# A change to a kernel

A Trainium2 kernel in Tile for eight cores. Each change is traced through the code before it is run; then its result is given, and at the end why.

## The inputs

From the reference program:

~~~python
D_MODEL = 1024
BATCH = 1
SEQ = 2048
DEPTH = 1
CHUNK = 64
N_MIXERS = 4
EXPAND = 2
D_INNER = EXPAND * D_MODEL
EPS = 1e-6
CONV_K = 31
FOX_HEAD_DIM = 128
FOX_HEADS = D_INNER // FOX_HEAD_DIM
QUERY_BLOCK = 128
GLA_HEADS = 4
GLA_KEY_DIM = D_INNER // 2
GLA_DK = GLA_KEY_DIM // GLA_HEADS
GLA_DV = D_INNER // GLA_HEADS
GLA_GATE_RANK = 16
GLA_GATE_NORM = 16.0
LRU_CONV_K = 4
LRU_BLOCKS = 16
LRU_BLOCK_W = D_INNER // LRU_BLOCKS
LRU_C = 8.0
kernel_name = "hybrid_interleaved_conv_fox_gla_rglru"
_drawn_inputs = setup_float32
def setup_float32(seed: int = 0) -> dict:
    key = jax.random.key(0)
    ks = iter(jax.random.split(key, 40))
    f32 = jnp.float32
    def nrm(shape, scale):
        return jax.random.normal(next(ks), shape, f32) * scale
    def gain(shape):
        return 1.0 + nrm(shape, 0.01)
    n0, n1, n2, n3 = _count(0), _count(1), _count(2), _count(3)
    E, D = D_INNER, D_MODEL
    a0 = jax.random.uniform(next(ks), (n3, E), f32, 0.9, 0.999)
    s = a0 ** (1.0 / LRU_C)
    lam = jnp.log(s) - jnp.log1p(-s)
    return {
        "x": nrm((BATCH, SEQ, D), 1.0),
        "norm_g": gain((DEPTH, D)),
        "final_g": gain((D,)),
        "conv_w_in": nrm((n0, D, 3 * E), D ** -0.5),
        "conv_w_dw": nrm((n0, CONV_K, E), CONV_K ** -0.5),
        "conv_b_dw": nrm((n0, E), 0.02),
        "conv_ln_g": gain((n0, E)),
        "conv_ln_b": nrm((n0, E), 0.02),
        "conv_w_out": nrm((n0, E, D), E ** -0.5),
        "fox_w_in": nrm((n1, D, 4 * E + FOX_HEADS), D ** -0.5),
        "fox_b_f": 2.0 + nrm((n1, FOX_HEADS), 0.5),
        "fox_w_out": nrm((n1, E, D), E ** -0.5),
        "gla_w_in": nrm((n2, D, 2 * GLA_KEY_DIM + 2 * E), D ** -0.5),
        "gla_w_g1": nrm((n2, D, GLA_GATE_RANK), D ** -0.5),
        "gla_w_g2": nrm((n2, GLA_GATE_RANK, GLA_KEY_DIM), GLA_GATE_RANK ** -0.5),
        "gla_b_g": nrm((n2, GLA_KEY_DIM), 0.02),
        "gla_gn_g": gain((n2, GLA_DV)),
        "gla_w_out": nrm((n2, E, D), E ** -0.5),
        "lru_w_in": nrm((n3, D, 2 * E), D ** -0.5),
        "lru_w_conv": nrm((n3, LRU_CONV_K, E), LRU_CONV_K ** -0.5),
        "lru_b_conv": nrm((n3, E), 0.02),
        "lru_w_a": nrm((n3, LRU_BLOCKS, LRU_BLOCK_W, LRU_BLOCK_W), LRU_BLOCK_W ** -0.5),
        "lru_b_a": nrm((n3, E), 0.02),
        "lru_w_x": nrm((n3, LRU_BLOCKS, LRU_BLOCK_W, LRU_BLOCK_W), LRU_BLOCK_W ** -0.5),
        "lru_b_x": nrm((n3, E), 0.02),
        "lru_lam": lam,
        "lru_w_out": nrm((n3, E, D), E ** -0.5),
    }
def setup_float32(seed=0):
    import zlib
    import numpy as np
    out = dict(_drawn_inputs(seed))
    spreads = {}
    factors = {'norm_g': 24.663,
     'final_g': 200.0,
     'conv_b_dw': 46.43,
     'conv_ln_g': 200.0,
     'conv_ln_b': 129.333}
    for name, (base, spread) in spreads.items():
        noise = np.random.default_rng([zlib.crc32(name.encode()), seed]).standard_normal(out[name].shape)
        drawn = base * np.exp(spread * noise) if base else spread * noise
        out[name] = __import__('jax').numpy.asarray(drawn.astype(out[name].dtype))
    for name, factor in factors.items():
        out[name] = (out[name] * factor).astype(out[name].dtype)
    return out
def setup_inputs():
    return {k: jnp.asarray(v).astype(jnp.bfloat16) for k, v in setup_float32(0).items()}
~~~

## The kernel

This version passes the check below.

~~~python
import concourse.bass as bass
import concourse.tile as tile
from concourse import mybir
from concourse.libnrt import ArmIdentity, CoreAddress, get_dma_mask_from_physical
from concourse.masks import make_identity
from concourse.replica_groups import logical_to_physical_core_id
F32 = mybir.dt.float32
BF16 = mybir.dt.bfloat16
ALU = mybir.AluOpType
ACT = mybir.ActivationFunctionType
GROUPS = [list(range(8))]
D = 1024
E = 2048
K = 31
EPS = 1e-6
def input_shard_spec():
    all8 = ("core_a", "core_b", "hbm")
    return {
        "conv_w_dw": (None, None, all8),
        "conv_b_dw": (None, all8),
    }
def kernel(tc: tile.TileContext, ins: dict, outs: list) -> None:
    nc = tc.nc
    x, w_in, w_out = ins["x"], ins["conv_w_in"], ins["conv_w_out"]
    w_dw, b_dw = ins["conv_w_dw"], ins["conv_b_dw"]
    out = outs[0]
    pid = nc.sync.partition_id()
    def after(dma, inst, why):
        tc.add_manual_dep(
            dma.ins, inst.ins.name,
            mybir.DependencyInfo(mybir.DependencyClass.Sync, mybir.DependencyReason.DATA), reason=why,
        )
    with (
        tc.tile_pool(name="const", bufs=1) as cp,
        tc.tile_pool(name="work", bufs=2) as wp,
        tc.tile_pool(name="ps_ab", bufs=3, space=bass.MemoryType.PSUM) as ps_ab,
        tc.tile_pool(name="ps_co", bufs=3, space=bass.MemoryType.PSUM) as ps_co,
        tc.tile_pool(name="ps_m", bufs=2, space=bass.MemoryType.PSUM) as ps_m,
    ):
        xo = cp.tile([128, 2, D], BF16, name="xo")
        for h in range(2):
            nc.sync.dma_start(out=xo[:, h, :], in_=x[0, bass.ds(pid * 128 + h * 1024, 128), :])
        gbr = cp.tile([32, 128], BF16, name="gbr")
        gnr = cp.tile([8, 128], BF16, name="gnr")
        nc.scalar.dma_start(out=gnr[:], in_=ins["norm_g"][0].rearrange("(a p) -> a p", p=128))
        w_in_k = w_in[0].rearrange("(k p) n -> p k n", p=128)
        w_out_k = w_out[0].rearrange("(k p) n -> p k n", p=128)
        wg = cp.tile([128, 8, E], BF16, name="wg")
        wab = cp.tile([128, 8, 2, 256], BF16, name="wab", tag="wab")
        wo = cp.tile([128, 16, D], BF16, name="wo")
        def load_wab(g):
            return nc.sync.dma_start(out=wab[:, :, g, :], in_=w_in_k[:, :, bass.ds(pid * 256 + g * E, 256)])
        def load_wg(lo, hi):
            return nc.sync.dma_start(out=wg[:, :, lo:hi], in_=w_in_k[:, :, 2 * E + lo : 2 * E + hi])
        load_wg(0, 256)
        load_wab(1)
        load_wg(256, 512)
        order = tc.manual_schedule(engines={mybir.EngineType.PE, mybir.EngineType.Pool})
        order.__enter__()
        head = tc.manual_schedule(engines={mybir.EngineType.DVE, mybir.EngineType.Activation})
        head.__enter__()
        mhalf = cp.tile([128, 1], F32, name="mhalf")
        nc.vector.memset(mhalf[:], -0.5)
        zw = wp.tile([128, 512], BF16, name="zw", tag="v")
        nc.vector.memset(zw[:], 0.0)
        ident = cp.tile([128, 128], BF16, name="ident")
        make_identity(nc, ident[:])
        tri = wp.tile([128, 128], BF16, name="tri", tag="t1", bufs=4)
        nc.gpsimd.memset(tri[:], 0.5)
        nc.gpsimd.affine_select(
            out=tri[:], in_=tri[:], compare_op=ALU.is_ge, fill=0.0, base=0, pattern=[[1, 128]], channel_multiplier=-1
        )
        onesb = cp.tile([128, 128], BF16, name="onesb")
        nc.vector.memset(onesb[:], 1.0)
        V = cp.tile([128, 64], BF16, name="V")
        nc.vector.memset(V[:], 0.0)
        warm = cp.tile([128, 1], F32, name="warm")
        nc.scalar.activation(warm[:], mhalf[:], ACT.Silu)
        wdw = cp.tile([32, 256], BF16, name="wdw")
        nc.scalar.dma_start(out=wdw[0:K, :], in_=w_dw[0])
        pw = ps_ab.tile([128, 512], F32, name="pw", tag="ab")
        def keep_warm(n):
            for i in range(n):
                nc.tensor.matmul(pw[:], lhsT=zw[:, 0:128], rhs=zw[:], start=True, stop=True)
        keep_warm(9)
        pgb = ps_m.tile([128, 8], BF16, name="pgb", tag="m")
        nc.tensor.transpose(pgb[:], gnr[:], ident[0:8, 0:8])
        gb = cp.tile([128, 40], F32, name="gb")
        keep_warm(9)
        W = cp.tile([128, 2, 64, 128], BF16, name="W")
        def zero_w(eng, i):
            return eng.memset(W[:, i // 4, (i % 4) * 16 : (i % 4) * 16 + 16, :].bitcast(F32), 0.0)
        for i in range(4):
            zero_w(nc.gpsimd, i)
        big = cp.tile([128, 4, 64], BF16, name="bigp")
        idq = ident[:].rearrange("p (c j) -> p c j", c=4)
        nc.vector.tensor_copy(big[:, :, 2:34], idq)
        nc.vector.tensor_copy(big[:, :, 34:64], idq[:, :, 0:30])
        nc.vector.tensor_copy(big[:, :, 0:2], idq[:, :, 30:32])
        pm = cp.tile([128, 32, 4, 32], BF16, name="pm", tag="vT")
        ba = big[:]
        nc.vector.tensor_copy(pm[:], bass.AP(ba.tensor, ba.offset + 1, [ba.ap[0], (1, 32), (64, 4), (1, 32)]))
        for i in range(4, 5):
            zero_w(nc.vector, i)
        def rstd_of(ms, add, tag):
            r = wp.tile([128, 1], F32, name="rs_" + tag, tag="rs_" + tag)
            ms2 = wp.tile([128, 1], F32, name="ms_" + tag, tag="ms_" + tag)
            nc.vector.tensor_scalar(ms2[:], ms, add, None, ALU.add)
            nc.gpsimd.tensor_tensor(out=r[:], in0=ms2[:], in1=mhalf[:], op=ALU.pow)
            return r
        def w_taps(blk):
            pes = []
            for q16 in range(2):
                pe = ps_co.tile([128, 16, 32], F32, name="pe", tag="co")
                pes.append(pe)
                for qq in range(16):
                    q = q16 * 16 + qq
                    nc.tensor.matmul(
                        pe[:, qq, :], lhsT=pm[:, 31 - q].rearrange("p c j -> p (c j)"),
                        rhs=V[:, blk * 32 : blk * 32 + 32], start=True, stop=True,
                    )
            return pes
        def w_fill(blk, pes):
            Em = wp.tile([128, 2, 32, 32], BF16, name="Em", tag="Em", bufs=1)
            for q16 in range(2):
                qs = slice(q16 * 16, q16 * 16 + 16)
                for m in range(2):
                    nc.vector.tensor_tensor(
                        out=Em[:, m, :, qs],
                        in0=pes[q16][:].rearrange("p q j -> p j q"),
                        in1=mask[:, m, qs].unsqueeze(1).to_broadcast([128, 32, 16]),
                        op=ALU.mult,
                    )
            for cg in range(4):
                ps = slice(cg * 32, cg * 32 + 32)
                dst = W[ps, :, blk * 32 : blk * 32 + 32, cg * 32 : cg * 32 + 32]
                if cg < 3:
                    nc.vector.tensor_copy(dst, Em[ps])
                else:
                    nc.scalar.activation(dst, Em[ps], ACT.Copy)
        hno = cp.tile([128, 2, 2, 8, 64], BF16, name="hno")
        hnb = [cp.tile([128, 2, 8, 512], BF16, name=f"hnb{h}", tag=f"hna{h}") for h in range(2)]
        hna = [[hnb[h][:, c] for c in range(2)] for h in range(2)]
        ya = [[cp.tile([128, 8, 128], BF16, name=f"ya{h}{b}") for b in range(2)] for h in range(2)]
        ys = [[cp.tile([128, 8, 128], BF16, name=f"ys{h}{b}", tag=f"ys{h}{b}") for b in range(2)] for h in range(2)]
        early = tc.collective(
            replica_groups=GROUPS,
            shared_outs=[t[:] for t in hnb] + [t[:] for p in ya for t in p],
            sems=8,
        )
        cc = early.__enter__()
        def send(i, dst, src, **pattern):
            inc = cc.remote_dma_broadcast_einops(dst, src, remote_sem=cc.sems[i], **pattern)
            cc.wait_inc(cc.sems[i], inc, acquire=[dst])
        rx = []
        def row_sums(h):
            sq = wp.tile([128, D], BF16, name="sq", tag="sq", bufs=1)
            ss = wp.tile([128, 2], F32, name="ss", tag="ss")
            nc.scalar.activation(
                sq[:, 0:512], xo[:, h, 0:512], ACT.Square, scale=1.0 / 32.0, accum_out=ss[:, 0:1]
            )
            nc.vector.scalar_tensor_tensor(
                sq[:, 512:1024], xo[:, h, 512:1024], 1.0 / D, xo[:, h, 512:1024], ALU.mult, ALU.mult,
                accum_out=ss[:, 1:2],
            )
            nc.vector.tensor_scalar(ss[:, 1:2], ss[:, 1:2], EPS, None, ALU.add)
            return ss
        ss0 = row_sums(0)
        rx.append(rstd_of(ss0[:, 0:1], ss0[:, 1:2], "x"))
        ss1 = row_sums(1)
        nc.scalar.dma_start(out=gbr[0:16, :], in_=ins["conv_ln_g"][0].rearrange("(a p) -> a p", p=128))
        nc.scalar.dma_start(out=gbr[16:32, :], in_=ins["conv_ln_b"][0].rearrange("(a p) -> a p", p=128))
        bbc = cp.tile([128, 256], BF16, name="bbc")
        nc.scalar.dma_start(out=bbc[:], in_=b_dw[0:1, :].to_broadcast([128, 256]))
        pts = []
        sg = cp.tile([128, 2, 2, 8, 128], BF16, name="sg")
        def gate(cb, hs):
            pg = ps_m.tile([128, 2, 128], F32, name="pg", tag="m")
            n = len(hs)
            for k in range(8):
                nc.tensor.matmul(
                    pg[:, 0:n, :], lhsT=wg[:, k, cb * 128 : cb * 128 + 128],
                    rhs=hno[:, hs[0] : hs[0] + n, :, k, :], start=(k == 0), stop=(k == 7),
                )
            nc.scalar.activation(sg[:, hs[0] : hs[0] + n, cb % 2, cb // 2, :], pg[:, 0:n, :], ACT.Silu)
        def scale_rows(h):
            hn = wp.tile([128, D], BF16, name="hn", tag="hn")
            nc.vector.tensor_scalar(hn[:], xo[:, h, :], rx[h][:], None, ALU.mult)
            pt = ps_m.tile([128, 8, 128], BF16, name="pt", tag="m")
            pts.append(pt)
            if h == 0:
                nc.vector.tensor_copy(gb[:, 32:40], pgb[:])
            for k in range(8):
                nc.tensor.transpose(pt[:, k, :], hn[:, k * 128 : (k + 1) * 128], ident[:])
        def share_rows(h):
            for c in range(2):
                cp_hn = nc.vector.tensor_tensor(
                    out=hno[:, h, c], in0=pts[h][:, :, c * 64 : c * 64 + 64],
                    in1=gb[:, 32:40].unsqueeze(2).to_broadcast([128, 8, 64]), op=ALU.mult,
                )
                send(h * 2 + c, hna[h][c], hno[:, h, c].rearrange("p k t -> p (k t)"), repeat="R p f -> S p R f")
                if h == 0 and c == 0:
                    after(load_wab(0), cp_hn, "first gather first")
        scale_rows(0)
        rx.append(rstd_of(ss1[:, 0:1], ss1[:, 1:2], "x"))
        keep_warm(5)
        share_rows(0)
        for cb in range(2):
            gate(cb, [0])
        scale_rows(1)
        mask = cp.tile([128, 2, 32], BF16, name="mask")
        for cg in range(4):
            ps = slice(cg * 32, cg * 32 + 32)
            nc.vector.tensor_copy(
                V[cg * 32 : cg * 32 + K, :].rearrange("k (b j) -> k b j", b=2),
                wdw[0:K, :].rearrange("k (b c j) -> k b c j", b=2, c=4)[:, :, cg, :],
            )
            nc.vector.tensor_copy(mask[ps, 0, :], tri[ps, cg * 32 : cg * 32 + 32])
        nc.vector.tensor_scalar(mask[:, 1, :], mask[:, 0, :], -1.0, 0.5, ALU.mult, ALU.add)
        pes0 = w_taps(0)
        share_rows(1)
        biasT = cp.tile([128, 2, 32], BF16, name="biasT")
        for cg in range(4):
            ps = slice(cg * 32, cg * 32 + 32)
            nc.vector.tensor_copy(biasT[ps], bbc[ps, :].rearrange("k (b c j) -> k b c j", b=2, c=4)[:, :, cg, :])
        identf = cp.tile([128, 128], F32, name="identf")
        nc.vector.tensor_copy(identf[:], ident[:])
        for cb in range(2, 4):
            gate(cb, [0])
        for cb in range(4):
            gate(cb, [1])
        pgb2 = ps_m.tile([128, 32], BF16, name="pgb2", tag="m")
        nc.tensor.transpose(pgb2[:], gbr[:], ident[0:32, 0:32])
        for i in range(5, 8):
            zero_w(nc.vector, i)
        w_fill(0, pes0)
        nc.vector.tensor_copy(gb[:, 0:32], pgb2[:])
        pid_v = nc.vector.partition_id()
        head.__exit__(None, None, None)
        vT = cp.tile([128, 2, 65, 32], BF16, name="vT", tag="vT")
        nc.vector.memset(vT[:, :, 0, :], 0.0)
        tanhs = []
        def ab(h, blk, c):
            hr = hna[h][c].rearrange("p r (k t) -> p k r t", k=8)
            pa = ps_ab.tile([128, 512], F32, name="pa", tag="ab")
            pb = ps_ab.tile([128, 512], F32, name="pb", tag="ab")
            for g, pp in ((1, pb), (0, pa)):
                for k in range(8):
                    nc.tensor.matmul(
                        pp[:], lhsT=wab[:, k, g, blk * 128 : blk * 128 + 128],
                        rhs=hr[:, k], start=(k == 0), stop=(k == 7),
                    )
            th = wp.tile([128, 512], F32, name="th", tag="th")
            tanhs.append(nc.scalar.activation(th[:], pb[:], ACT.Tanh, scale=0.5))
            v = wp.tile([128, 512], BF16, name="v", tag="v")
            nc.vector.scalar_tensor_tensor(v[:], th[:], 1.0, pa[:], ALU.add, ALU.mult)
            dst = vT[:, blk, 1 + h * 32 : 33 + h * 32, :].rearrange("p (r c i) j -> p r c (i j)", r=8, c=2)[:, :, c, :]
            nc.vector.transpose(dst, v[:].rearrange("p (r t) -> p r t", r=8))
        def conv(h, blk):
            yv = wp.tile([128, 32, 32], BF16, name="yv", tag="hn")
            for jh in range(2):
                pc = ps_co.tile([128, 16, 32], F32, name="pc", tag="co")
                for jj in range(16):
                    j = jh * 16 + jj
                    for m in range(2):
                        nc.tensor.matmul(
                            pc[:, jj, :], lhsT=W[:, m, blk * 32 + j, :],
                            rhs=vT[:, blk, h * 32 + 1 - m : h * 32 + 33 - m, j],
                            start=(m == 0), stop=(m == 1),
                        )
                nc.vector.tensor_tensor(
                    out=yv[:, :, jh * 16 : jh * 16 + 16].rearrange("p b j -> p j b"),
                    in0=pc[:],
                    in1=biasT[:, blk, jh * 16 : jh * 16 + 16].unsqueeze(2).to_broadcast([128, 16, 32]),
                    op=ALU.add,
                )
            nc.vector.transpose(ys[h][blk][:].rearrange("p s t -> p (s t)"), yv[:].rearrange("p b j -> p (b j)"))
            send(
                4 + h * 2 + blk, ya[h][blk][:].rearrange("p s t -> p (s t)"), ys[h][blk][:].rearrange("p s t -> p (s t)"),
                rearrange="R p (S f) -> S p (R f)", sizes={"f": 128},
            )
        z = [None, None]
        bc = [None, None]
        stat = [None, None]
        def sums(h):
            y = ya[h]
            pgm = ps_co.tile([128, 128], F32, name="pgm", tag="co")
            psm = ps_co.tile([128, 4], F32, name="psm", tag="co")
            for i in range(16):
                nc.tensor.matmul(
                    psm[:, 0:1], lhsT=y[i // 8][:, i % 8, :], rhs=onesb[:, 0:1], start=(i == 0), stop=(i == 15)
                )
            for i in range(16):
                yc = y[i // 8][:, i % 8, :]
                nc.tensor.matmul(pgm[:], lhsT=yc, rhs=yc, start=(i == 0), stop=(i == 15))
            dg = wp.tile([128, 128], F32, name="dg", tag="dg")
            st = wp.tile([128, 3], F32, name="st", tag="st")
            dm = wp.tile([128, 2, 128], BF16, name="dm", tag="dm")
            nc.vector.tensor_scalar(st[:, 0:1], psm[:, 0:1], 1.0 / E, None, ALU.mult)
            nc.vector.tensor_tensor(out=st[:, 1:2], in0=st[:, 0:1], in1=st[:, 0:1], op=ALU.mult)
            nc.vector.scalar_tensor_tensor(
                dg[:], pgm[:], 1.0 / E, identf[:], ALU.mult, ALU.mult, accum_out=st[:, 2:3]
            )
            ms = wp.tile([128, 1], F32, name="ms_y", tag="ms_y")
            nc.vector.tensor_scalar(ms[:], st[:, 2:3], st[:, 1:2], EPS, ALU.subtract, ALU.add)
            rs = wp.tile([128, 1], F32, name="rs_y", tag="rs_y")
            nc.gpsimd.tensor_tensor(out=rs[:], in0=ms[:], in1=mhalf[:], op=ALU.pow)
            nc.vector.tensor_scalar(dm[:, 0, :], identf[:], st[:, 0:1], None, ALU.mult)
            nc.vector.tensor_scalar(dm[:, 1, :], identf[:], rs[:], None, ALU.mult)
            stat[h] = dm
        def spread(h):
            dm = stat[h]
            pbc = ps_m.tile([128, 2, 128], F32, name="pbc", tag="m")
            b = wp.tile([128, 2, 128], BF16, name="bc", tag="bc")
            nc.tensor.matmul(pbc[:], lhsT=onesb[:], rhs=dm[:], start=True, stop=True)
            nc.vector.tensor_copy(b[:], pbc[:])
            bc[h] = b
        def normalise(h, qs):
            b = bc[h]
            if z[h] is None:
                z[h] = [cp.tile([128, 8, 128], BF16, name=f"z{h}{b}", tag=f"ys{h}{b}") for b in range(2)]
            for q in qs:
                rs = slice(q * 2, q * 2 + 2)
                for blk in range(2):
                    t1 = wp.tile([128, 2, 128], BF16, name="t1", tag="t1", bufs=4)
                    nc.vector.tensor_tensor(
                        out=t1[:], in0=ya[h][blk][:, rs, :], in1=b[:, 0:1, :].to_broadcast([128, 2, 128]),
                        op=ALU.subtract,
                    )
                    nc.vector.tensor_tensor(
                        out=t1[:], in0=t1[:], in1=b[:, 1:2, :].to_broadcast([128, 2, 128]), op=ALU.mult
                    )
                    t2 = wp.tile([128, 2, 128], BF16, name="t2", tag="t2", bufs=4)
                    for i in range(2):
                        cb = (q * 2 + i) * 2 + blk
                        nc.scalar.activation(
                            t2[:, i, :], t1[:, i, :], ACT.Silu, bias=gb[:, 16 + cb : 17 + cb], scale=gb[:, cb : cb + 1]
                        )
                    nc.vector.tensor_tensor(out=z[h][blk][:, rs, :], in0=t2[:], in1=sg[:, h, blk, rs, :], op=ALU.mult)
        po = [[None, None], [None, None]]
        pq = []
        def resid_quarters():
            po[1][0] = ps_co.tile([128, 512], F32, name="po", tag="co")
            nc.tensor.matmul(po[1][0][:], lhsT=ident[:], rhs=xo[:, 1, 0:512], start=True, stop=False)
            for i in range(2):
                pool, tag = ((ps_co, "co"), (ps_ab, "ab"))[i]
                t = pool.tile([128, 256], F32, name=f"pq{i}", tag=tag)
                nc.tensor.matmul(
                    t[:], lhsT=ident[:], rhs=xo[:, 1, 512 + i * 256 : 768 + i * 256], start=True, stop=False
                )
                pq.append(t)
        def proj_quarter(i):
            for cb in range(16):
                nc.tensor.matmul(
                    pq[i][:], lhsT=z[1][cb % 2][:, cb // 2, :], rhs=wo[:, cb, 512 + i * 256 : 768 + i * 256],
                    start=False, stop=(cb == 15),
                )
        def resid(h):
            for dh in range(2):
                pool, tag = (ps_ab, "ab") if h == 0 else (ps_co, "co")
                po[h][dh] = pool.tile([128, 512], F32, name="po", tag=tag)
                nc.tensor.matmul(
                    po[h][dh][:], lhsT=ident[:], rhs=xo[:, h, dh * 512 : dh * 512 + 512], start=True, stop=False
                )
        def proj(h, cbs, dhs):
            for cb in cbs:
                for dh in dhs:
                    nc.tensor.matmul(
                        po[h][dh][:], lhsT=z[h][cb % 2][:, cb // 2, :], rhs=wo[:, cb, dh * 512 : dh * 512 + 512],
                        start=False, stop=(cb == 15),
                    )
        fg = cp.tile([128, D], BF16, name="fg")
        arriving = {}
        for k in range(8):
            place = ArmIdentity(k, n=128)
            home = logical_to_physical_core_id(place.logical - place.logical % 8, 0)
            if place.pa.phys != home:
                arriving[place.logical % 8] = get_dma_mask_from_physical(place.pa.phys, home).bit_count()
        def to_root(dst, src, sem_of, waits, barrier=None):
            for arm in tc.SwitchCoreId([mybir.EngineType.Pool], n=128):
                rank = arm.logical % 8
                home = logical_to_physical_core_id(arm.logical - rank, arm.node_id_4)
                if rank:
                    to = CoreAddress.from_physical(home)
                    late.remote_dma(
                        dst(rank), src, remote_sem=late.sems[sem_of(rank)], pid=to.pnc, routing_id=to.rid,
                        dma_engine_mask=get_dma_mask_from_physical(arm.pa.phys, home),
                    )
                else:
                    if barrier is not None:
                        late.wait_entry_barrier(synchronizes=[barrier])
                    for sem, count, ap in waits:
                        late.wait_inc(late.sems[sem], count, acquire=[ap])
        def square_sum(h, dh, ss):
            sq = wp.tile([128, 512], BF16, name="sq2", tag="sq", bufs=1)
            nc.scalar.activation(sq[:], po[h][dh][:], ACT.Square, scale=1.0 / 32.0, accum_out=ss[:, dh : dh + 1])
        def rows_of(h):
            return out[0, h * 1024 : h * 1024 + 1024, :].rearrange("(r p) f -> p r f", p=128)
        def finish_first():
            of = [wp.tile([128, 512], F32, name=f"of{dh}", tag="th") for dh in range(2)]
            ss = wp.tile([128, 2], F32, name="ss2", tag="ss2")
            ob = wp.tile([128, D], BF16, name="ob", tag="hn")
            for dh in range(2):
                ds = slice(dh * 512, dh * 512 + 512)
                square_sum(0, dh, ss)
                nc.vector.tensor_tensor(out=of[dh][:], in0=po[0][dh][:], in1=fg[:, ds], op=ALU.mult)
                if dh == 0:
                    nc.vector.tensor_scalar(ss[:, 0:1], ss[:, 0:1], EPS, None, ALU.add)
            r = rstd_of(ss[:, 1:2], ss[:, 0:1], "o")
            for dh in range(2):
                nc.vector.tensor_scalar(ob[:, dh * 512 : dh * 512 + 512], of[dh][:], r[:], None, ALU.mult)
            return ob
        def deliver_first(ob):
            dst = og[0]
            to_root(
                lambda rank: dst[:, rank], ob[:], lambda rank: 0,
                [(0, sum(arriving.values()), dst[:])], barrier=dst[:],
            )
            with tc.If(pid == 0):
                nc.sync.dma_start(out=rows_of(0)[:, 0, :], in_=ob[:])
                nc.sync.dma_start(out=rows_of(0)[:, 1:8, :], in_=dst[:, 1:8, :])
        ob1f = cp.tile([128, D // 2 + 1], F32, name="ob1")
        ob1 = ob1f[:].bitcast(BF16)
        ss1o = cp.tile([128, 3], F32, name="ss1o")
        def finish_left():
            sq = wp.tile([128, 512], BF16, name="sq2", tag="sq", bufs=1)
            nc.scalar.activation(sq[:], po[1][0][:], ACT.Square, scale=1.0 / 32.0, accum_out=ss1o[:, 0:1])
            nc.vector.tensor_tensor(out=ob1[:, 0:512], in0=po[1][0][:], in1=fg[:, 0:512], op=ALU.mult)
            nc.vector.tensor_scalar(ss1o[:, 0:1], ss1o[:, 0:1], EPS, None, ALU.add)
            dst = og[1]
            to_root(lambda rank: dst[:, rank, 0:256], ob1f[:, 0:256], lambda rank: rank, [])
        def finish_right():
            of = [wp.tile([128, 256], F32, name=f"ofq{i}", tag="th") for i in range(2)]
            ms = wp.tile([128, 1], F32, name="ms_o", tag="ms_o")
            rcol = ob1f[:, 512:513]
            for i in range(2):
                sq = wp.tile([128, 256], BF16, name="sq2", tag="sq", bufs=1)
                nc.scalar.activation(sq[:], pq[i][:], ACT.Square, scale=1.0 / 32.0, accum_out=ss1o[:, 1 + i : 2 + i])
                if i == 0:
                    nc.vector.tensor_scalar(ss1o[:, 0:1], ss1o[:, 0:1], ss1o[:, 1:2], None, ALU.add)
                    nc.vector.tensor_tensor(
                        out=of[0][:], in0=pq[0][:], in1=fg[:, 512:768], op=ALU.mult
                    )
            nc.vector.tensor_scalar(ms[:], ss1o[:, 2:3], ss1o[:, 0:1], None, ALU.add)
            nc.gpsimd.tensor_tensor(out=rcol, in0=ms[:], in1=mhalf[:], op=ALU.pow)
            nc.vector.tensor_tensor(out=of[1][:], in0=pq[1][:], in1=fg[:, 768:1024], op=ALU.mult)
            nc.scalar.activation(ob1[:, 512:768], of[0][:], ACT.Copy, scale=rcol)
            nc.vector.tensor_scalar(ob1[:, 768:1024], of[1][:], rcol, None, ALU.mult)
            own = wp.tile([128, 512], BF16, name="own", tag="v")
            nc.vector.tensor_scalar(own[:], ob1[:, 0:512], rcol, None, ALU.mult)
            dst = og[1]
            to_root(
                lambda rank: dst[:, rank, 256:513], ob1f[:, 256:513], lambda rank: rank,
                [(rank, 2 * arriving[rank], dst[:, rank]) for rank in range(1, 8)],
            )
            rows = rows_of(1)
            for arm in tc.Switch({mybir.EngineType.SP: pid, mybir.EngineType.DVE: pid_v}, 8):
                if arm == 0:
                    nc.sync.dma_start(out=rows[:, 0, 0:512], in_=own[:])
                    nc.sync.dma_start(out=rows[:, 0, 512:1024], in_=ob1[:, 512:1024])
                    for rank in (1, 2, 4, 5, 6, 7, 3):
                        full = dst[:, rank]
                        half = full.bitcast(BF16)
                        nc.vector.tensor_scalar(half[:, 0:512], half[:, 0:512], full[:, 512:513], None, ALU.mult)
                        nc.sync.dma_start(out=rows[:, rank, :], in_=half[:, 0:D])
        ab(0, 0, 0)
        w_fill(1, w_taps(1))
        for lo, hi in ((512, 1024), (1024, 1536), (1536, 2048)):
            after(load_wg(lo, hi), tanhs[0], "gathers first")
        for c in range(4):
            after(
                nc.sync.dma_start(out=wo[:, c * 4 : (c + 1) * 4, :], in_=w_out_k[:, c * 4 : (c + 1) * 4, :]),
                tanhs[0], "gathers first",
            )
        after(
            nc.sync.dma_start(out=fg[:], in_=ins["final_g"][:].unsqueeze(0).to_broadcast([128, D])),
            tanhs[0], "gathers first",
        )
        ab(0, 1, 0)
        ab(0, 0, 1)
        ab(0, 1, 1)
        conv(0, 0)
        for cb in range(4, 8):
            gate(cb, [0])
        conv(0, 1)
        for cb in range(8, 16):
            gate(cb, [0])
        ab(1, 0, 0)
        sums(0)
        ab(1, 0, 1)
        spread(0)
        normalise(0, [0, 1])
        ab(1, 1, 0)
        conv(1, 0)
        normalise(0, [2, 3])
        ab(1, 1, 1)
        resid(0)
        proj(0, range(0, 4), [0, 1])
        conv(1, 1)
        proj(0, range(4, 16), [0, 1])
        with tc.manual_schedule(engines={mybir.EngineType.DVE, mybir.EngineType.Activation}):
            sums(1)
            ob0 = finish_first()
        for cb in range(4, 8):
            gate(cb, [1])
        spread(1)
        early.__exit__(None, None, None)
        og = [
            cp.tile([128, 8, D], BF16, name="og0", tag="hna0"),
            cp.tile([128, 8, D // 2 + 1], F32, name="og1", tag="hna1"),
        ]
        late_cm = tc.collective(replica_groups=GROUPS, shared_outs=[t[:] for t in og], sems=8)
        late = late_cm.__enter__()
        deliver_first(ob0)
        for cb in range(8, 16):
            gate(cb, [1])
        normalise(1, [0, 1, 2, 3])
        resid_quarters()
        proj(1, range(0, 16), [0])
        proj_quarter(0)
        proj_quarter(1)
        finish_left()
        with tc.manual_schedule(engines={mybir.EngineType.DVE, mybir.EngineType.Activation}):
            finish_right()
        late_cm.__exit__(None, None, None)
        order.__exit__(None, None, None)
~~~

## The check

Each version is built for the chip and then run in the instruction-level simulator with its race detector on. The run must end, and the outputs must be finite and agree with the reference within bounds. A version can fail by a data race, a semaphore race, a deadlock, NaN or inf, wrong values, a read of memory that it has not written, or a refusal by the build. The simulator fills memory that was never written with NaN and refuses most reads of bytes that still belong to an earlier tile. Tile gives a tile its slot at its first write; tiles of one tag take their slots in the order in which the code first writes them, while other ready work may be reordered; a deadlock over slots is found when the kernel is built. The race detector takes semaphore waits and drains, with what follows from them, as order. Queue order serves between TensorE's matmuls and transposes, except in the row-tile case below; on another engine it does not order a compute instruction's write after an earlier compute instruction's read, whatever the distance. It also counts as data races, when nothing orders them, two engines on one PSUM bank and 32-partition quadrant, reads included; two matmuls from different row tiles of one tiling mode into one bank and quadrant; and two Pool instructions in which different Q7 cores both read or both write the same 16 partitions, the cores being counted from each operand's start partition. A wait on an engine's compute instruction covers its earlier compute instructions. Most reads of SBUF or PSUM bytes last written under another tensor's name are refused, padding included.

## Change 1, to the kernel above

~~~diff
--- before.py
+++ after.py
@@ -65,7 +65,7 @@
         nc.vector.memset(zw[:], 0.0)
         ident = cp.tile([128, 128], BF16, name="ident")
         make_identity(nc, ident[:])
-        tri = wp.tile([128, 128], BF16, name="tri", tag="t1", bufs=4)
+        tri = cp.tile([128, 128], BF16, name="tri")
         nc.gpsimd.memset(tri[:], 0.5)
         nc.gpsimd.affine_select(
             out=tri[:], in_=tri[:], compare_op=ALU.is_ge, fill=0.0, base=0, pattern=[[1, 128]], channel_multiplier=-1
@@ -235,7 +235,6 @@
             zero_w(nc.vector, i)
         w_fill(0, pes0)
         nc.vector.tensor_copy(gb[:, 0:32], pgb2[:])
-        pid_v = nc.vector.partition_id()
         head.__exit__(None, None, None)
         vT = cp.tile([128, 2, 65, 32], BF16, name="vT", tag="vT")
         nc.vector.memset(vT[:, :, 0, :], 0.0)
@@ -282,7 +281,8 @@
         z = [None, None]
         bc = [None, None]
         stat = [None, None]
-        def sums(h):
+        CBS = [(half * 4 + i) * 2 + blk for half in range(2) for blk in range(2) for i in range(4)]
+        def sums(h, before=None, between=None):
             y = ya[h]
             pgm = ps_co.tile([128, 128], F32, name="pgm", tag="co")
             psm = ps_co.tile([128, 4], F32, name="psm", tag="co")
@@ -293,9 +293,11 @@
             for i in range(16):
                 yc = y[i // 8][:, i % 8, :]
                 nc.tensor.matmul(pgm[:], lhsT=yc, rhs=yc, start=(i == 0), stop=(i == 15))
-            dg = wp.tile([128, 128], F32, name="dg", tag="dg")
+            dg = wp.tile([128, 128], F32, name="dg", tag="dg", bufs=1)
+            if before is not None:
+                before()
             st = wp.tile([128, 3], F32, name="st", tag="st")
-            dm = wp.tile([128, 2, 128], BF16, name="dm", tag="dm")
+            dm = wp.tile([128, 2, 128], BF16, name="dm", tag="dm", bufs=1)
             nc.vector.tensor_scalar(st[:, 0:1], psm[:, 0:1], 1.0 / E, None, ALU.mult)
             nc.vector.tensor_tensor(out=st[:, 1:2], in0=st[:, 0:1], in1=st[:, 0:1], op=ALU.mult)
             nc.vector.scalar_tensor_tensor(
@@ -306,6 +308,8 @@
             rs = wp.tile([128, 1], F32, name="rs_y", tag="rs_y")
             nc.gpsimd.tensor_tensor(out=rs[:], in0=ms[:], in1=mhalf[:], op=ALU.pow)
             nc.vector.tensor_scalar(dm[:, 0, :], identf[:], st[:, 0:1], None, ALU.mult)
+            if between is not None:
+                between()
             nc.vector.tensor_scalar(dm[:, 1, :], identf[:], rs[:], None, ALU.mult)
             stat[h] = dm
         def spread(h):
@@ -315,28 +319,34 @@
             nc.tensor.matmul(pbc[:], lhsT=onesb[:], rhs=dm[:], start=True, stop=True)
             nc.vector.tensor_copy(b[:], pbc[:])
             bc[h] = b
-        def normalise(h, qs):
-            b = bc[h]
+        t1s = {}
+        def centre(h, ch, on_dve):
             if z[h] is None:
                 z[h] = [cp.tile([128, 8, 128], BF16, name=f"z{h}{b}", tag=f"ys{h}{b}") for b in range(2)]
-            for q in qs:
-                rs = slice(q * 2, q * 2 + 2)
-                for blk in range(2):
-                    t1 = wp.tile([128, 2, 128], BF16, name="t1", tag="t1", bufs=4)
-                    nc.vector.tensor_tensor(
-                        out=t1[:], in0=ya[h][blk][:, rs, :], in1=b[:, 0:1, :].to_broadcast([128, 2, 128]),
-                        op=ALU.subtract,
-                    )
-                    nc.vector.tensor_tensor(
-                        out=t1[:], in0=t1[:], in1=b[:, 1:2, :].to_broadcast([128, 2, 128]), op=ALU.mult
-                    )
-                    t2 = wp.tile([128, 2, 128], BF16, name="t2", tag="t2", bufs=4)
-                    for i in range(2):
-                        cb = (q * 2 + i) * 2 + blk
-                        nc.scalar.activation(
-                            t2[:, i, :], t1[:, i, :], ACT.Silu, bias=gb[:, 16 + cb : 17 + cb], scale=gb[:, cb : cb + 1]
-                        )
-                    nc.vector.tensor_tensor(out=z[h][blk][:, rs, :], in0=t2[:], in1=sg[:, h, blk, rs, :], op=ALU.mult)
+            blk, rs = ch % 2, slice((ch // 2) * 4, (ch // 2) * 4 + 4)
+            t1 = wp.tile([128, 4, 128], BF16, name="t1", tag="t1", bufs=3)
+            nc.vector.tensor_tensor(
+                out=t1[:], in0=ya[h][blk][:, rs, :], in1=bc[h][:, 0:1, :].to_broadcast([128, 4, 128]), op=ALU.subtract
+            )
+            nc.vector.tensor_tensor(
+                out=t1[:], in0=t1[:], in1=bc[h][:, 1:2, :].to_broadcast([128, 4, 128]), op=ALU.mult
+            )
+            t2 = wp.tile([128, 4, 128], BF16, name="t2", tag="t2", bufs=2)
+            for i in range(4):
+                cb = ((ch // 2) * 4 + i) * 2 + blk
+                gain, shift = gb[:, cb : cb + 1], gb[:, 16 + cb : 17 + cb]
+                if on_dve:
+                    nc.vector.tensor_scalar(t1[:, i, :], t1[:, i, :], gain, shift, ALU.mult, ALU.add)
+                else:
+                    nc.scalar.activation(t2[:, i, :], t1[:, i, :], ACT.Silu, bias=shift, scale=gain)
+            if on_dve:
+                nc.scalar.activation(t2[:], t1[:], ACT.Silu)
+            t1s[h, ch] = t2
+        def gated(h, ch):
+            blk, rs = ch % 2, slice((ch // 2) * 4, (ch // 2) * 4 + 4)
+            nc.vector.tensor_tensor(
+                out=z[h][blk][:, rs, :], in0=t1s[h, ch][:], in1=sg[:, h, blk, rs, :], op=ALU.mult
+            )
         po = [[None, None], [None, None]]
         pq = []
         def resid_quarters():
@@ -350,10 +360,10 @@
                 )
                 pq.append(t)
         def proj_quarter(i):
-            for cb in range(16):
+            for cb in CBS:
                 nc.tensor.matmul(
                     pq[i][:], lhsT=z[1][cb % 2][:, cb // 2, :], rhs=wo[:, cb, 512 + i * 256 : 768 + i * 256],
-                    start=False, stop=(cb == 15),
+                    start=False, stop=(cb == CBS[15]),
                 )
         def resid(h):
             for dh in range(2):
@@ -367,7 +377,7 @@
                 for dh in dhs:
                     nc.tensor.matmul(
                         po[h][dh][:], lhsT=z[h][cb % 2][:, cb // 2, :], rhs=wo[:, cb, dh * 512 : dh * 512 + 512],
-                        start=False, stop=(cb == 15),
+                        start=False, stop=(cb == CBS[15]),
                     )
         fg = cp.tile([128, D], BF16, name="fg")
         arriving = {}
@@ -396,19 +406,26 @@
             nc.scalar.activation(sq[:], po[h][dh][:], ACT.Square, scale=1.0 / 32.0, accum_out=ss[:, dh : dh + 1])
         def rows_of(h):
             return out[0, h * 1024 : h * 1024 + 1024, :].rearrange("(r p) f -> p r f", p=128)
-        def finish_first():
-            of = [wp.tile([128, 512], F32, name=f"of{dh}", tag="th") for dh in range(2)]
-            ss = wp.tile([128, 2], F32, name="ss2", tag="ss2")
+        first = {}
+        def first_half(dh):
+            if dh == 0:
+                first["of"] = [wp.tile([128, 512], F32, name=f"of{i}", tag="th") for i in range(2)]
+                first["ss"] = wp.tile([128, 2], F32, name="ss2", tag="ss2")
+            of, ss = first["of"], first["ss"]
+            square_sum(0, dh, ss)
+            nc.vector.tensor_tensor(
+                out=of[dh][:], in0=po[0][dh][:], in1=fg[:, dh * 512 : dh * 512 + 512], op=ALU.mult
+            )
+            if dh == 0:
+                nc.vector.tensor_scalar(ss[:, 0:1], ss[:, 0:1], EPS, None, ALU.add)
+            else:
+                first["r"] = rstd_of(ss[:, 1:2], ss[:, 0:1], "o")
+        def first_scale():
             ob = wp.tile([128, D], BF16, name="ob", tag="hn")
             for dh in range(2):
-                ds = slice(dh * 512, dh * 512 + 512)
-                square_sum(0, dh, ss)
-                nc.vector.tensor_tensor(out=of[dh][:], in0=po[0][dh][:], in1=fg[:, ds], op=ALU.mult)
-                if dh == 0:
-                    nc.vector.tensor_scalar(ss[:, 0:1], ss[:, 0:1], EPS, None, ALU.add)
-            r = rstd_of(ss[:, 1:2], ss[:, 0:1], "o")
-            for dh in range(2):
-                nc.vector.tensor_scalar(ob[:, dh * 512 : dh * 512 + 512], of[dh][:], r[:], None, ALU.mult)
+                nc.vector.tensor_scalar(
+                    ob[:, dh * 512 : dh * 512 + 512], first["of"][dh][:], first["r"][:], None, ALU.mult
+                )
             return ob
         def deliver_first(ob):
             dst = og[0]
@@ -454,15 +471,16 @@
                 [(rank, 2 * arriving[rank], dst[:, rank]) for rank in range(1, 8)],
             )
             rows = rows_of(1)
-            for arm in tc.Switch({mybir.EngineType.SP: pid, mybir.EngineType.DVE: pid_v}, 8):
-                if arm == 0:
-                    nc.sync.dma_start(out=rows[:, 0, 0:512], in_=own[:])
-                    nc.sync.dma_start(out=rows[:, 0, 512:1024], in_=ob1[:, 512:1024])
-                    for rank in (1, 2, 4, 5, 6, 7, 3):
-                        full = dst[:, rank]
-                        half = full.bitcast(BF16)
-                        nc.vector.tensor_scalar(half[:, 0:512], half[:, 0:512], full[:, 512:513], None, ALU.mult)
-                        nc.sync.dma_start(out=rows[:, rank, :], in_=half[:, 0:D])
+            turns = (1, 2, 4, 5, 6, 7, 3)
+            for rank in turns:
+                full = dst[:, rank]
+                half = full.bitcast(BF16)
+                nc.vector.tensor_scalar(half[:, 0:512], half[:, 0:512], full[:, 512:513], None, ALU.mult)
+            with tc.If(pid == 0):
+                nc.sync.dma_start(out=rows[:, 0, 0:512], in_=own[:])
+                nc.sync.dma_start(out=rows[:, 0, 512:1024], in_=ob1[:, 512:1024])
+                for rank in turns:
+                    nc.sync.dma_start(out=rows[:, rank, :], in_=dst[:, rank].bitcast(BF16)[:, 0:D])
         ab(0, 0, 0)
         w_fill(1, w_taps(1))
         for lo, hi in ((512, 1024), (1024, 1536), (1536, 2048)):
@@ -489,34 +507,48 @@
         sums(0)
         ab(1, 0, 1)
         spread(0)
-        normalise(0, [0, 1])
+        for ch in range(2):
+            centre(0, ch, False)
+            gated(0, ch)
         ab(1, 1, 0)
         conv(1, 0)
-        normalise(0, [2, 3])
+        for ch in range(2, 4):
+            centre(0, ch, False)
+            gated(0, ch)
         ab(1, 1, 1)
         resid(0)
-        proj(0, range(0, 4), [0, 1])
+        proj(0, CBS[0:4], [0, 1])
         conv(1, 1)
-        proj(0, range(4, 16), [0, 1])
-        with tc.manual_schedule(engines={mybir.EngineType.DVE, mybir.EngineType.Activation}):
-            sums(1)
-            ob0 = finish_first()
-        for cb in range(4, 8):
-            gate(cb, [1])
-        spread(1)
-        early.__exit__(None, None, None)
         og = [
             cp.tile([128, 8, D], BF16, name="og0", tag="hna0"),
             cp.tile([128, 8, D // 2 + 1], F32, name="og1", tag="hna1"),
         ]
+        nc.gpsimd.memset(og[1][:], 0.0)
+        proj(0, CBS[4:16], [0, 1])
+        dve = tc.manual_schedule(engines={mybir.EngineType.DVE})
+        dve.__enter__()
+        sums(1, before=lambda: first_half(0), between=lambda: first_half(1))
+        for cb in (4, 6, 5, 7):
+            gate(cb, [1])
+        spread(1)
+        centre(1, 0, True)
+        ob0 = first_scale()
+        early.__exit__(None, None, None)
         late_cm = tc.collective(replica_groups=GROUPS, shared_outs=[t[:] for t in og], sems=8)
         late = late_cm.__enter__()
         deliver_first(ob0)
-        for cb in range(8, 16):
+        centre(1, 1, False)
+        for cb in CBS[8:16]:
             gate(cb, [1])
-        normalise(1, [0, 1, 2, 3])
+        gated(1, 0)
+        centre(1, 2, True)
+        gated(1, 1)
+        centre(1, 3, True)
+        gated(1, 2)
+        gated(1, 3)
+        dve.__exit__(None, None, None)
         resid_quarters()
-        proj(1, range(0, 16), [0])
+        proj(1, CBS, [0])
         proj_quarter(0)
         proj_quarter(1)
         finish_left()
~~~

### Trace

1. Hunks in order.
 - `tri` leaves tag `t1` of `wp` for its own slot in `cp`.
 - `pid_v` goes.
 - `CBS` is added. `sums` gains two callbacks, and `dg` and `dm` go to `bufs=1`.
 - `normalise` becomes `centre` and `gated`, with `[128,4,128]` tiles, `t1` at 3 slots and `t2` at 2.
 - `proj` and `proj_quarter` follow `CBS`.
 - `finish_first` is split into `first_half` and `first_scale`.
 - The DVE scaling in `finish_right` leaves the Switch and runs on every core; the DMAs sit under `tc.If(pid == 0)`.
 - `og` is made before `early.__exit__`, with a Pool memset of `og[1]`. DVE order is manual from `sums(1)` through `gated(1, 3)`.

2. Space, as `t1` grows. Constants per partition:
 - xo 4096, gbr and gnr 512, wg 32768, wab 8192, wo 32768, W 32768: 111104.
 - vT slot 8320, hno 4096, hna0 16384, hna1 16416, ya 8192, ys 8192, sg 8192: 69792, running total 180896.
 - ident, onesb, tri 768; V 128; wdw 512; gb 160; big 512; bbc 512; mask and biasT 256; identf 512; fg 2048; ob1 2080 padded; mhalf, warm, ss1o 96: 7584, running total 188480.
 
 Work pool:
 - v 2048, t1 3072, t2 2048, Em 4096, sq 2048, hn 4096, th 4096, dg 512, dm 512, bc 1024: 23552.
 - Small tags rs_x, ms_x, ss, st, ms_y, rs_y, ss2, rs_o, ms_o at 64 each: 576.
 
 The sum is 212608. The Trainium skill's SBUF page gives about 208 KiB usable, which is 212992. It fits with little left; the old total was 256 lower.

3. Does `CBS` cover each block once? Half 0, blk 0 gives 0, 2, 4, 6; blk 1 gives 1, 3, 5, 7; then 8, 10, 12, 14 and 9, 11, 13, 15. `CBS[15]` is 15, so `stop` falls on the last matmul. `proj(0, CBS[0:4])` reads `z[0][0][:, 0:4]`, which `gated(0, 0)` writes. Chunk 3 has blk 1 and rows 4:8, and cb = (4+i)*2+1 = 9..15. Gain, shift and `sg` indices agree with `cb % 2, cb // 2`.

4. Are the gates written before `gated(1, ch)`? Early gates covered cb 0..3 for h=1, the new loop covers 4, 6, 5, 7, and `CBS[8:16]` the rest, all traced ahead of `gated(1, 0)`.

5. New operands: `nc.vector.tensor_scalar(t1[:, i, :], t1[:, i, :], gain, shift, ALU.mult, ALU.add)` has two `[128,1]` pointers, both F32 from `gb`. The VectorE page requires two such scalars to share a dtype, and they do. All operands start at partition 0. The result is rounded to bf16 before Silu. The argument is of order 200, so the rounding is about 2^-9 relative, the same size as the rounding `t1` already had. Values stay close.

6. Can DVE's fixed order lock with slots? Call the h=1 chunks a, b, c, d. centre a writes t1 #1, and ACT writes t2 #1. centre b takes t1 #2 and t2 #2. gated a frees t2 #1, centre c takes t1 #3 and t2 #1. gated b frees t2 #2. centre d takes t1 #1, free once ACT has read a. Then gated c and gated d follow. Nothing waits on a later DVE instruction. ACT has no manual order here, so it is not held in an awkward sequence.

7. `sums(1)` callbacks: DVE runs `first_half(0)`, then st, dg, ms, `dm[:,0]`, `first_half(1)`, then `dm[:,1]`. Pool order is the rs_y `pow`, then the rs_o `pow`. The first needs `ms`, already issued on DVE; the second needs `ms2` from `first_half(1)`; `dm[:,1]` needs rs only. `first_half` needs `po[0]`, whose matmuls precede `sums(1)` on PE. The one `dm` slot is freed by `spread(0)`, traced much earlier, and `dg` by `sums(0)`. `pgm` and `psm` take co slots freed by earlier evacuations of `pc`. ACT and DVE both read `po[0][dh]`; Tile serialises a same-bank pair. No cycle.

8. The memset: `nc.gpsimd.memset(og[1][:], 0.0)` claims slot hna1, last held by `hnb[1]`. Local readers are the `ab(1, …)` matmuls, all earlier on PE and ahead of `proj(0, CBS[4:16])`. Remote writers are the peers' sends into `hna[1][c]`, each covered by `cc.wait_inc(cc.sems[i], inc, acquire=[dst])` before the matmuls read. So no peer write can land after the memset.

9. Could the claim lock because `early` is still open? The slot needs `hnb[1]` released after its accessors. If `early.__exit__` accessed its shared outs, the Pool memset, ahead of it in Pool's manual order, would wait on a later instruction. The body of the exit is not printed. `ya`, also shared outs, is read after the exit in both versions by the h=1 normalisation, so the exit does not end those tiles. No printed access of `hnb[1]` follows the memset.

10. Can a peer's `late.remote_dma` into the root's `og[1]` overtake the root's memset? `og` is named in `shared_outs` when `late` opens, after the memset in trace order. The ready signal must cover earlier accesses of those tiles, just as it had to cover the readers of the old slot. The signal's code is not printed; the memset is an ordinary tracked write of a named shared out.

11. Non-root cores now run `half[:, 0:512] * full[:, 512:513]` for ranks 1..7 on their own `og[1]`. No remote data comes there, so the bytes would be those of `hnb[1]`; the memset writes all 8×513 words under the name `og1`. The product is 0·0 = 0 and is never sent out, since the DMAs are under `tc.If(pid == 0)`.

12. On the root, the scaling follows `to_root` with waits `(rank, 2 * arriving[rank], dst[:, rank])` acquiring each whole row, which covers left and right parts. Columns 256:513 include the rstd word 512. Each rank's DMA reads `dst[:, rank].bitcast(BF16)[:, 0:D]` after its scaling, by Tile's tracking. `pid_v` has no remaining user.

13. `tri`: both Pool writes come before the `mask` copies, under its own slot; the `t1` tag loses that tenant and no order depended on it. `ob` in tag hn follows `yv`, whose transposes come earlier.

14. Weighing: arithmetic, coverage and slots close. The riskiest access is the early `og[1]` memset; step 8's acquiring waits close it against the peers' sends into `hna[1][c]`, step 10's unprinted ready signal has to cover the late rows, and step 9's unseen exit is another remaining doubt, which would be a deadlock. Space is tight but fits. The forecast is a pass.

Verdict before the run: it passes the check (chance of passing: 70 in 100).

### Result

The version passed the check.

## Why change 1 passed

A near version read memory that it had not written, or went out of bounds:

~~~text
concourse.bass_interp.WorkerFailure: Worker process crashed during simulation: 5 (exit code 1)
Worker 5 raised RuntimeError: Attempt to read data for sbuf tensor og1_1299 (id: 111) accessed memory that's potentially conflicting with
- hnb1_183 (line 142, id: 26)
~~~

From that version to this one:

~~~diff
--- before.py
+++ after.py
@@ -520,4 +520,9 @@
         proj(0, CBS[0:4], [0, 1])
         conv(1, 1)
+        og = [
+            cp.tile([128, 8, D], BF16, name="og0", tag="hna0"),
+            cp.tile([128, 8, D // 2 + 1], F32, name="og1", tag="hna1"),
+        ]
+        nc.gpsimd.memset(og[1][:], 0.0)
         proj(0, CBS[4:16], [0, 1])
         dve = tc.manual_schedule(engines={mybir.EngineType.DVE})
@@ -530,9 +535,4 @@
         ob0 = first_scale()
         early.__exit__(None, None, None)
-        og = [
-            cp.tile([128, 8, D], BF16, name="og0", tag="hna0"),
-            cp.tile([128, 8, D // 2 + 1], F32, name="og1", tag="hna1"),
-        ]
-        nc.vector.memset(og[1][:, :, D // 2 : D // 2 + 1], 1.0)
         late_cm = tc.collective(replica_groups=GROUPS, shared_outs=[t[:] for t in og], sems=8)
         late = late_cm.__enter__()
~~~

The risky spot is the scaling that now runs on every core: `nc.vector.tensor_scalar(half[:, 0:512], half[:, 0:512], full[:, 512:513], None, ALU.mult)` for the seven ranks in `turns`. Only rank 0 receives rows in `og[1]`; elsewhere no peer writes it. It shares tag `hna1` with `hnb[1]`, so on the other cores those bytes would still be `hnb1`'s.

`nc.gpsimd.memset(og[1][:], 0.0)` closes this: it covers all 8×513 words under `og1`'s name, both the left half that the scaling reads and the factor column. The deciding rule comes from the check's text: most reads of SBUF or PSUM bytes last written under another tensor's name are refused.

The near version wrote only the factor column, `nc.vector.memset(og[1][:, :, D // 2 : D // 2 + 1], 1.0)`. Worker 5 then read `og1_1299` over bytes of `hnb1_183`; the message names no instruction, but that `tensor_scalar` is the only printed read of `og[1]` outside `tc.If(pid == 0)`.

The memset overwrites no arriving data. Sends into `hna[1][c]` are declared with `acquire=[dst]`, so this core's later write waits for their counts. On rank 0 the scaling waits for the late rows, through the counts that `late.wait_inc(late.sems[sem], count, acquire=[ap])` declares; what keeps those rows from landing before the memset is not printed (step 10), and only the passed run speaks for it. The other cores' products are never stored: the output DMAs stand under `tc.If(pid == 0)`.

On a chip. No chip run of this version is shown, and a pass in the simulator leaves that open.

The trace in hindsight. The forecast was right, and step 11 decided it: it named the old bytes of `hnb[1]` and the full memset that replaces them.

Step 2's numbers recount as stated: 111104, 180896, 188480, 23552 and 576, with a sum of 212608.

Steps 9 and 10 rested on unprinted code of `early.__exit__` and the ready signal; the result settles both for the simulator, with no lock and no race reported.

To carry over. When work that ran only on the receiving core is made to run on every core, check that each byte it reads was written under that tile's own name on cores that receive nothing, above all where the tile reuses another's slot.
